# A change to a kernel

A Trainium2 kernel in Tile for eight cores. Each change is traced through the code before it is run; then its result is given, and at the end why.

## The inputs

From the reference program:

~~~python
D_MODEL = 1024
BATCH = 1
SEQ = 512
DEPTH = 1
CHUNK = 64
SUB_CHUNK = 16
HG_DK = 128
HG_HEADS = D_MODEL // HG_DK
HG_DV = D_MODEL // HG_HEADS
HG_FD = HG_HEADS * HG_DK
HG_DI = HG_HEADS * HG_DV
LB_TAIL_LOGIT = 2.0
GM_BLOCK = 128
GM_WIDTH = D_MODEL
GM_GROUPS = 8
GM_CG = GM_WIDTH // GM_GROUPS
D_FF = -(-8 * D_MODEL // (3 * 256)) * 256
IN_WIDTH = 2 * HG_FD + 2 * HG_DI + 2 * GM_WIDTH + 2 * D_MODEL
IN_SPLITS = (HG_FD, 2 * HG_FD, 2 * HG_FD + HG_DI, 2 * HG_FD + 2 * HG_DI,
             2 * HG_FD + 2 * HG_DI + GM_WIDTH, 2 * HG_FD + 2 * HG_DI + 2 * GM_WIDTH,
             2 * HG_FD + 2 * HG_DI + 2 * GM_WIDTH + D_MODEL)
DEEPNORM_ALPHA = (2.0 * DEPTH) ** 0.25
DEEPNORM_BETA = (8.0 * DEPTH) ** -0.25
LN_EPS = 1e-5
RMS_EPS = 1e-6
kernel_name = "hybrid_hgrn2_gmlp_deepnorm_adaln_block"
_first_inputs = setup_float32
_narrow_inputs = setup_float32
~~~

The reference program's inputs, by name, type and shape, before any split over the cores:

~~~text
x: bfloat16 [1, 512, 1024]
c: bfloat16 [1, 1024]
w_ada: bfloat16 [1, 1024, 6144]
b_ada: bfloat16 [1, 6144]
w_in: bfloat16 [1, 1024, 8192]
b_gate: bfloat16 [1, 2, 1024]
hgrn_lb_logits: bfloat16 [2, 1024]
hgrn_norm_w: bfloat16 [1, 128]
w_proj_a: bfloat16 [1, 1024, 1024]
gmlp_ln_w: bfloat16 [1, 1024]
gmlp_ln_b: bfloat16 [1, 1024]
gmlp_ws: bfloat16 [1, 8, 128, 128]
gmlp_bs: bfloat16 [1, 8, 128]
w_proj_b: bfloat16 [1, 1024, 1024]
w_out: bfloat16 [1, 1024, 1024]
ln1_w: bfloat16 [1, 1024]
ln1_b: bfloat16 [1, 1024]
w_ffn_in: bfloat16 [1, 1024, 5632]
w_ffn_out: bfloat16 [1, 2816, 1024]
ln2_w: bfloat16 [1, 1024]
ln2_b: bfloat16 [1, 1024]
~~~

## The kernel

This version passes the check below.

~~~python
from concourse import mybir
import concourse.bass as bass
from concourse.masks import make_identity
BF = mybir.dt.bfloat16
F32 = mybir.dt.float32
OP = mybir.AluOpType
AF = mybir.ActivationFunctionType
ET = mybir.EngineType
AXES = ("core_a", "core_b", "hbm")
GROUPS = [list(range(8))]
ALPHA = 2.0 ** 0.25
LN_EPS = 1e-5
RMS_EPS = 1e-6
LN_HALF = -0.6931471805599453
def input_shard_spec():
    return {
        "x": (None, AXES, None),
        "c": (None, AXES),
        "w_ada": (None, AXES, None),
        "w_ffn_out": (None, AXES, None),
        "w_proj_a": (None, None, AXES),
        "w_proj_b": (None, None, AXES),
        "gmlp_ws": (None, AXES, None, None),
        "gmlp_bs": (None, AXES, None),
        "b_gate": (None, None, AXES),
        "hgrn_lb_logits": (None, AXES),
        "gmlp_ln_w": (None, AXES),
        "gmlp_ln_b": (None, AXES),
    }
def kernel(tc, ins, outs):
    nc = tc.nc
    out = outs[0]
    V, S, G, T = nc.vector, nc.scalar, nc.gpsimd, nc.tensor
    D = nc.sync
    KORD = [0, 4, 1, 5, 2, 6, 3, 7]
    with tc.sbuf_pool(name="sb", bufs=1) as sb, tc.psum_pool(name="ps", bufs=1) as pp:
        TAGS = {"uT": "B", "hu": "B", "h1": "R1", "sf": "R1", "hn": "R2", "lf": "R2", "cu": "R3", "hA": "R3", "yA": "R1", "kv": "K4", "gt": "K4", "grow": "R4", "g2row": "R4"}
        def t(shape, dt, name):
            if name in TAGS:
                return sb.tile(shape, dt, name=name, tag=TAGS[name], bufs=1)
            return sb.tile(shape, dt, name=name)
        def bank(tag, bufs, dt=F32, n=512):
            return pp.tile([128, n], dt, name=tag, tag=tag, bufs=bufs)
        def zb():
            return bank("z", 3)
        def tb_(dt=F32):
            return bank("t", 2, dt, 512 if dt == F32 else 1024)
        def hb():
            return bank("h", 2)
        def sbk():
            return bank("s", 1)
        def after(dma, what, why):
            tc.add_manual_dep(dma.ins, what.ins.name,
                              mybir.DependencyInfo(mybir.DependencyClass.Sync, mybir.DependencyReason.DATA),
                              reason=why)
            return dma
        mp0a = t([128, 8, 16], F32, "mp0a")
        mva = t([128, 8, 16], F32, "mva")
        mp2a = t([128, 8, 24], F32, "mp2a")
        xg = t([128, 2, 8, 256], BF, "xg")
        ogall = t([128, 2, 8, 256], BF, "ogall")
        gmall = t([128, 2, 8, 256], BF, "gmall")
        tr = t([128, 8, 64], BF, "tr")
        hg = t([128, 2, 8, 256], BF, "hg")
        fr = t([128, 2, 8, 256], BF, "fr")
        fin = t([128, 2, 8, 256], BF, "fin")
        dests = [mp0a, mva, mp2a, xg, ogall, gmall, tr, hg, fr, fin]
        with tc.collective(replica_groups=GROUPS, shared_outs=[d[:] for d in dests], sems=17) as cc, \
                tc.manual_schedule(engines={ET.PE, ET.Activation, ET.DVE, ET.Pool, ET.SP}):
            sems = list(cc.sems)
            gates = t([128, 64], F32, "gates")
            ngate = [0]
            def gate():
                ngate[0] += 1
                return G.memset(gates[:, ngate[0]:ngate[0] + 1], 0.0)
            def send(dst, src, kind="gather"):
                r = sems.pop()
                kw = dict(repeat="R p f -> S p R f") if kind == "gather" else dict(rearrange="R p S f -> S p R f")
                inc = cc.remote_dma_broadcast_einops(dst, src, remote_sem=r, **kw)
                cc.wait_inc(r, inc, acquire=[dst])
            lnh = t([128, 1], F32, "lnh")
            V.memset(lnh[:], LN_HALF)
            dum = t([128, 4], F32, "dum")
            S.activation(dum[:, 0:1], lnh[:], AF.Sigmoid)
            xr = t([128, 512], BF, "xr")
            D.dma_start(out=xr[:], in_=ins["x"][0, :, :].rearrange("t (h d) -> h t d", h=2))
            cc_ = t([128, 1], BF, "cc_")
            D.dma_start(out=cc_[:], in_=ins["c"][0, :].rearrange("(p o) -> p o", o=1))
            wada = t([128, 6144], BF, "wada")
            D.dma_start(out=wada[:, 0:2048], in_=ins["w_ada"][0, :, 0:2048])
            pid = D.partition_id()
            win = ins["w_in"][0, :, :].rearrange("(k p) n -> p k n", p=128)
            w = {}
            def load_sec(name, s):
                w[name] = t([128, 8, 128], BF, "w_" + name)
                return D.dma_start(out=w[name][:], in_=win[:, :, bass.ds(pid * 128 + s * 1024, 128)])
            load_sec("f", 1)
            load_sec("q", 0)
            vec = t([56, 128], BF, "vec")
            D.dma_start(out=vec[0:48, :], in_=ins["b_ada"][0, :].rearrange("(k p) -> k p", p=128))
            D.dma_start(out=vec[48:50, :], in_=ins["b_gate"][0, :, :])
            D.dma_start(out=vec[50:52, :], in_=ins["hgrn_lb_logits"][:, :])
            D.dma_start(out=vec[52:53, :], in_=ins["hgrn_norm_w"][:, :])
            D.dma_start(out=vec[53:54, :], in_=ins["gmlp_ln_w"][:, :])
            idf = t([128, 128], F32, "idf")
            make_identity(nc, idf[:])
            mhalf = t([128, 4], F32, "mhalf")
            G.memset(mhalf[:], -0.5)
            fold = t([128, 2, 64], F32, "fold")
            for h in range(2):
                V.tensor_tensor(fold[:, h, :], idf[:, 0:64], idf[:, 64:128], OP.add)
            V.tensor_scalar(fold[:], fold[:], 1.0 / 1024.0, None, OP.mult)
            foldm = fold[:].rearrange("p a b -> p (a b)")
            def pe_warm(n, alloc=tb_):
                pw_ = alloc()
                for _ in range(n):
                    T.matmul(pw_[:], idb[:], warm[:], start=True, stop=True)
            def bn_parts(bsts, nm):
                mv = t([128, 2], F32, nm + "mv")
                V.bn_aggr(mv[:], bsts)
                V.scalar_tensor_tensor(mv[:, 1:2], mv[:, 0:1], mv[:, 0:1], mv[:, 1:2], OP.mult, OP.add)
                return mv[:]
            def fold_stats(parts, nm, fm=None):
                ps = tb_()
                fm = foldm if fm is None else fm
                for i, p in enumerate(parts):
                    T.matmul(ps[:, 0:2], fm, p, start=i == 0, stop=i == len(parts) - 1)
                var = t([128, 1], F32, nm + "var")
                V.tensor_scalar(var[:], ps[:, 0:1], ps[:, 0:1], ps[:, 1:2], OP.mult, OP.subtract)
                V.tensor_scalar(var[:], var[:], -1.0, LN_EPS, OP.mult, OP.add)
                rs = t([128, 1], F32, nm + "rs")
                G.tensor_tensor(rs[:], var[:], mhalf[:, 0:1], OP.pow)
                return ps[:, 0:1], rs[:]
            junk = t([128, 512], BF, "junk")
            junkd = t([128, 512], BF, "junkd")
            def transpose_send(xn, m, r, dst, nm):
                hx = t([128, 512], BF, nm + "x")
                xs = t([128, 512], BF, nm + "s")
                for j in range(2):
                    sl = slice(j * 256, (j + 1) * 256)
                    V.tensor_scalar(hx[:, sl], xn[:, sl], m, r, OP.subtract, OP.mult)
                pts = []
                for j in range(2):
                    pt = tb_(BF)
                    for b in range(2):
                        T.transpose(pt[:, b * 128:(b + 1) * 128], hx[:, (2 * j + b) * 128:(2 * j + b + 1) * 128], idb[:])
                    pts.append(pt)
                V.tensor_copy(xs[:, 0:256], pts[0][:, 0:256])
                send(dst[:, 0, :, :], xs[:, 0:256])
                S.copy(xs[:, 256:512], pts[1][:, 0:256])
                send(dst[:, 1, :, :], xs[:, 256:512])
            def modulate(g, sc, sh, u):
                for kp in range(8):
                    k = KORD[kp]
                    o = u[:, kp, :].rearrange("p (r t) -> p r t", r=8)
                    i = g[:, kp // 4, :, (kp % 4) * 64:(kp % 4) * 64 + 64]
                    if kp in (2, 6):
                        S.activation(o, i, AF.Identity, scale=sc[:, k:k + 1], bias=sh[:, k:k + 1])
                    else:
                        V.tensor_scalar(o, i, sc[:, k:k + 1], sh[:, k:k + 1], OP.mult, OP.add)
            mod = t([128, 48], F32, "mod")
            def mod_send(lo, hi, dst, nm, part=None, alloc=tb_):
                n = hi - lo
                pm = alloc()
                for j in range(lo, hi):
                    T.matmul(pm[:, j - lo:j - lo + 1], wada[:, j * 128:(j + 1) * 128], cond[:], start=True, stop=True)
                if dst is None:
                    V.tensor_copy(part, pm[:, 0:n])
                else:
                    part = t([128, n], F32, nm)
                    cp = (V.tensor_copy if lo == 0 else S.copy)(part[:], pm[:, 0:n])
                    send(dst[:], part[:])
                    return cp
            def mod_fin(lo, hi, src):
                V.tensor_reduce(mod[:, lo:hi], src.rearrange("p r n -> p n r"), mybir.AxisListType.X, OP.add)
                V.tensor_tensor(mod[:, lo:hi], mod[:, lo:hi], vecT[:, lo:hi], OP.add)
            csig = t([128, 1], F32, "csig")
            idb = t([128, 128], BF, "idb")
            V.tensor_copy(idb[:], idf[:])
            warm = t([128, 512], BF, "warm")
            V.memset(warm[:], 0.0)
            xst = t([128, 2], F32, "xst")
            V.tensor_scalar(junkd[:], xr[:], 1.0, 0.0, OP.mult, OP.add, accum_out=xst[:, 0:1])
            S.activation(junk[:], xr[:], AF.Square, accum_out=xst[:, 1:2])
            S.activation(csig[:], cc_[:], AF.Sigmoid)
            cond = t([128, 1], BF, "cond")
            V.tensor_tensor(cond[:], cc_[:], csig[:], OP.mult)
            m0, r0 = fold_stats([xst[:]], "x")
            mod_send(0, 16, mp0a, "mp0")
            pe_warm(1, hb)
            transpose_send(xr, m0, r0, xg, "x")
            gx = gate()
            pe_warm(4, hb)
            foldq = t([128, 4, 32], F32, "foldq")
            V.tensor_tensor(foldq[:], fold[:, 0, 0:32].unsqueeze(1).to_broadcast([128, 4, 32]),
                            fold[:, 0, 32:64].unsqueeze(1).to_broadcast([128, 4, 32]), OP.add)
            foldqm = t([128, 128], F32, "foldqm")
            V.tensor_scalar(foldqm[:], foldq[:].rearrange("p a b -> p (a b)"), 256.0, None, OP.mult)
            foldqs = foldq[:].rearrange("p a b -> p (a b)")
            ones1 = t([1, 128], BF, "ones1")
            V.memset(ones1[:], 1.0)
            rst = t([128, 256], F32, "rst")
            V.memset(rst[:], 0.0)
            V.memset(rst[:].rearrange("p (b i) -> p b i", i=16)[:, :, 0:1], 1.0)
            rsm = t([128, 256], F32, "rsm")
            V.tensor_scalar(rsm[:], rst[:], -1.0, 1.0, OP.mult, OP.add)
            PP = t([128, 8, 5, 4], F32, "PP")
            V.memset(PP[:], 1.0)
            V.tensor_reduce(mod[:, 0:16], mp0a[:].rearrange("p r n -> p n r"), mybir.AxisListType.X, OP.add)
            vecT = t([128, 54], F32, "vecT")
            pv = tb_(BF)
            T.transpose(pv[:, 0:54], vec[0:54, :], idb[0:54, 0:54])
            V.tensor_copy(vecT[:], pv[:, 0:54])
            V.tensor_scalar(vecT[:, 8:16], vecT[:, 8:16], 1.0, None, OP.add)
            V.tensor_tensor(mod[:, 0:16], mod[:, 0:16], vecT[:, 0:16], OP.add)
            pe_warm(2, hb)
            xq = t([128, 2, 256], BF, "xq")
            after(load_sec("u", 4), gx, "x first")
            wiv = t([128, 8, 256], BF, "wiv")
            D.dma_start(out=wiv[:, :, 0:128], in_=win[:, :, bass.ds(pid * 128 + 2 * 1024, 128)])
            D.dma_start(out=wiv[:, :, 128:256], in_=win[:, :, bass.ds(pid * 128 + 5 * 1024, 128)])
            load_sec("g", 3)
            for a in range(2):
                D.dma_start(out=xq[:, a, :], in_=ins["x"][0, a * 32:a * 32 + 32, :].rearrange("t (q d) -> q t d", q=4))
            ws = t([128, 128], BF, "ws")
            D.dma_start(out=ws[:], in_=ins["gmlp_ws"][0, 0, :, :])
            lnb_b = t([128, 128], BF, "lnb_b")
            D.dma_start(out=lnb_b[:], in_=ins["gmlp_ln_b"][0, :].partition_broadcast(128))
            bs_b = t([1, 128], BF, "bs_b")
            D.dma_start(out=bs_b[:], in_=ins["gmlp_bs"][0, :, :])
            D.dma_start(out=wada[:, 2048:3072], in_=ins["w_ada"][0, :, 2048:3072])
            load_sec("ga", 6)
            load_sec("gb", 7)
            wpa = t([128, 8, 128], BF, "wpa")
            D.dma_start(out=wpa[:], in_=ins["w_proj_a"][0, :, :].rearrange("(k p) n -> p k n", p=128))
            rows = {}
            def load_row(n):
                rows[n] = t([128, 256], BF, n)
                return D.dma_start(out=rows[n][:], in_=ins[n][0, :].rearrange("(q d) -> q d", q=4)
                            .unsqueeze(1).to_broadcast([4, 32, 256]))
            wpb = t([128, 8, 128], BF, "wpb")
            wpv = ins["w_proj_b"][0, :, :].rearrange("(k p) n -> p k n", p=128)
            D.dma_start(out=wpb[:, 0:4, :], in_=wpv[:, 0:4, :])
            mask = t([128, 64], BF, "mask")
            G.memset(mask[:], 1.0)
            G.affine_select(out=mask[:], in_=mask[:], pattern=[[1, 64]], compare_op=OP.is_ge, fill=0.0,
                            base=64, channel_multiplier=-1)
            G.affine_select(out=mask[0:64, :], in_=mask[0:64, :], pattern=[[1, 64]], compare_op=OP.is_ge, fill=0.0,
                            base=0, channel_multiplier=-1)
            kv = t([128, 4, 8, 64], BF, "kv")
            G.memset(kv[:], 0.0)
            sels = {}
            for lo, n in ((16, 24), (40, 48)):
                sels[lo] = t([48, 8, 128], BF, "sel%d" % lo)
                G.tensor_copy(sels[lo][0:n, :, :], idb[0:n, lo:lo + 8].unsqueeze(2).to_broadcast([n, 8, 128]))
            ax = t([128, 2, 256], F32, "ax")
            uT = t([128, 8, 512], BF, "uT")
            modulate(xg, mod[:, 8:16], mod[:, 0:8], uT)
            V.tensor_scalar(vecT[:, 32:40], vecT[:, 32:40], 1.0, None, OP.add)
            lbd = t([128, 1], F32, "lbd")
            V.tensor_tensor(lbd[:], vecT[:, 50:51], vecT[:, 51:52], OP.subtract)
            lb = t([128, 1], F32, "lb")
            S.activation(lb[:], lbd[:], AF.Sigmoid)
            omlb = t([128, 1], F32, "omlb")
            V.tensor_scalar(omlb[:], lb[:], -1.0, 1.0, OP.mult, OP.add)
            nomlb = t([128, 1], F32, "nomlb")
            V.tensor_scalar(nomlb[:], lb[:], 1.0, -1.0, OP.mult, OP.add)
            nwh = t([128, 1], F32, "nwh")
            V.tensor_scalar(nwh[:], vecT[:, 52:53], 0.5, None, OP.mult)
            bgh = t([128, 2], F32, "bgh")
            V.tensor_scalar(bgh[:], vecT[:, 48:50], 0.5, None, OP.mult)
            lnw = vecT[:, 53:54]
            def proj_mm(z, wt, kps):
                for kp in kps:
                    T.matmul(z[:], wt[:, KORD[kp], :], uT[:, kp, :], start=kp == 0, stop=kp == 7)
            def proj(wt):
                z = zb()
                proj_mm(z, wt, range(8))
                return z
            zf = zb()
            zq = zb()
            proj_mm(zf, w["f"], range(0, 4))
            proj_mm(zq, w["q"], range(0, 4))
            proj_mm(zf, w["f"], range(4, 8))
            proj_mm(zq, w["q"], range(4, 8))
            sf = t([128, 512], F32, "sf")
            S.activation(sf[:], zf[:], AF.Sigmoid)
            S.preload_act_table_set("natural_log_exp_and_others")
            HF = [slice(0, 256), slice(256, 512)]
            cu = t([128, 512], F32, "cu")
            lf = t([128, 512], F32, "lf")
            kk = t([128, 512], BF, "kk")
            iL = t([128, 512], BF, "iL")
            thq = t([128, 512], BF, "thq")
            Lt = cu[:].rearrange("p (c i s) -> p c i s", c=8, i=4)[:, :, :, 15]
            def decay(h):
                V.tensor_tensor_scan(cu[:, HF[h]], rst[:], sf[:, HF[h]], 1.0, OP.max, OP.mult)
            V.tensor_scalar(sf[:], sf[:], omlb[:], lb[:], OP.mult, OP.add)
            decay(0)
            V.tensor_scalar(kk[:], sf[:], -1.0, 1.0, OP.mult, OP.add)
            for h in range(2):
                S.activation(lf[:, HF[h]], sf[:, HF[h]], AF.Ln)
            for h in range(2):
                V.tensor_tensor_scan(lf[:, HF[h]], rsm[:], lf[:, HF[h]], 0.0, OP.mult, OP.add)
                S.activation(iL[:, HF[h]], lf[:, HF[h]], AF.Exp, scale=-1.0)
            q = t([128, 512], BF, "q")
            kU = t([128, 512], BF, "kU")
            ql = t([128, 512], BF, "ql")
            qC = t([128, 512], BF, "qC")
            kvd = kv[:].rearrange("p i c (j s) -> p i c j s", j=4)
            def v4(tile, h):
                return tile[:, HF[h]].rearrange("p (c j s) -> p c j s", c=4, j=4)
            def kside(h):
                cs = slice(4 * h, 4 * h + 4)
                for i in range(4):
                    V.tensor_tensor(PP[:, cs, i + 1, 0:i + 1], PP[:, cs, i, 0:i + 1],
                                    Lt[:, cs, i:i + 1].to_broadcast([128, 4, i + 1]), OP.mult)
                    V.tensor_tensor(kvd[:, i, cs, i, :], v4(kk, h)[:, :, i, :], v4(iL, h)[:, :, i, :], OP.mult)
                for j in range(3):
                    G.tensor_tensor(kvd[:, 3, cs, j, :], kvd[:, j, cs, j, :],
                                    PP[:, cs, 3, j:j + 1].to_broadcast([128, 4, 16]), OP.mult)
            def qside(h):
                cs = slice(4 * h, 4 * h + 4)
                for i in (2, 1):
                    for j in range(i):
                        V.tensor_tensor(kvd[:, i, cs, j, :], kvd[:, j, cs, j, :],
                                        PP[:, cs, i, j:j + 1].to_broadcast([128, 4, 16]), OP.mult)
            def qpart(h, which=(0, 1)):
                if which in (0, (0, 1)):
                    V.scalar_tensor_tensor(q[:, HF[h]], thq[:, HF[h]], 1.0, zq[:, HF[h]], OP.add, OP.mult)
                if which in (1, (0, 1)):
                    V.scalar_tensor_tensor(ql[:, HF[h]], q[:, HF[h]], 0.5, cu[:, HF[h]], OP.mult, OP.mult)
            def kUside(h):
                cs = slice(4 * h, 4 * h + 4)
                for j in range(4):
                    G.tensor_tensor(v4(kU, h)[:, :, j, :], kvd[:, j, cs, j, :],
                                    PP[:, cs, 4, j:j + 1].to_broadcast([128, 4, 16]), OP.mult)
            def qCside(h):
                V.tensor_tensor(v4(qC, h), v4(ql, h),
                                PP[:, 4 * h:4 * h + 4, 0:4, 0:1].to_broadcast([128, 4, 4, 16]), OP.mult)
            vtok = t([128, 4, 128], BF, "vtok")
            vg = t([128, 4, 128], BF, "vg")
            vst = t([128, 16], F32, "vst")
            ziv = []
            def iv(hh, aa=(0, 1)):
                if aa[0] == 0:
                    ziv.append((zb() if hh == 0 else hb())[:].rearrange("p (a n) -> p a n", a=2))
                for a in aa:
                    tt = hh * 2 + a
                    for kp in range(8):
                        T.matmul(ziv[hh][:, a, :], uT[:, kp, tt * 128:(tt + 1) * 128], wiv[:, KORD[kp], :],
                                 start=kp == 0, stop=kp == 7)
            psc = {}
            A = t([128, 4, 128], BF, "A")
            G.memset(A[:], 0.0)
            zer = t([128, 128], BF, "zer")
            G.memset(zer[:], 0.0)
            kUT = t([128, 4, 128], BF, "kUT")
            def scores(h, m=True):
                p = psc[h] = sbk()
                for c in range(4 * h, 4 * h + 4):
                    o = (c % 2) * 64
                    b = (c % 4) // 2
                    for i in range(4):
                        T.matmul(p[o:o + 64, b * 64 + 16 * i:b * 64 + 16 * i + 16], kv[:, i, c, :],
                                 ql[:, c * 64 + 16 * i:c * 64 + 16 * i + 16], start=True, stop=True)
                if m:
                    scores_mask(h)
            def scores_mask(h):
                p = psc[h]
                for o in (0, 64):
                    V.tensor_tensor(A[o:o + 64, 2 * h:2 * h + 2, o:o + 64],
                                    p[o:o + 64, 0:128].rearrange("p (b m) -> p b m", b=2),
                                    mask[o:o + 64, :].unsqueeze(1).to_broadcast([64, 2, 64]), OP.mult)
            pks = {}
            def kU_T(h, c=True):
                pk = pks[h] = tb_(BF)
                for b in range(2):
                    T.transpose(pk[:, b * 128:(b + 1) * 128], kU[:, (2 * h + b) * 128:(2 * h + b + 1) * 128], idb[:])
                if c:
                    kU_Tc(h)
            def kU_Tc(h):
                pk = pks[h]
                V.tensor_copy(kUT[:, 2 * h:2 * h + 2, :], pk[:, 0:256].rearrange("p (b n) -> p b n", b=2))
            Sb = [None] * 8
            Sf = [None] * 8
            Us = {}
            def states_mm(h):
                pe_, po_ = hb(), (zb() if h == 0 else tb_())
                last = 4 if h == 0 else 3
                U = [(pe_ if i % 2 == 0 else po_)[:, (i // 2) * 128:(i // 2) * 128 + 128] for i in range(last)]
                Us[h] = U
                for i in range(last):
                    n = 4 * h + i
                    o = (n % 2) * 64
                    T.matmul(U[i], kUT[o:o + 64, n // 2, :], vtok[o:o + 64, n // 2, :],
                             start=True, stop=True)
            def states_chain(h, idx):
                U = Us[h]
                for i in idx:
                    n = 4 * h + i
                    Sf[n] = t([128, 128], F32, "Sf%d" % n)
                    Sb[n] = t([128, 128], BF, "Sb%d" % n)
                    if n == 0:
                        V.tensor_copy(Sf[0][:], U[0])
                    else:
                        V.scalar_tensor_tensor(Sf[n][:], Sf[n - 1][:], PP[:, n, 4, 0:1], U[i],
                                               OP.mult, OP.add)
                    S.copy(Sb[n][:], Sf[n][:])
            pos = {}
            def outs_(h, mid=None):
                po = hb() if h == 0 else sbk()
                pos[h] = po
                for b in range(2):
                    reg = po[:, b * 128:b * 128 + 128]
                    T.matmul(reg, A[:, 2 * h + b, :], vtok[:, 2 * h + b, :], start=True, stop=False)
                    if mid and b == 1:
                        mid()
                    for c in range(4 * h + 2 * b, 4 * h + 2 * b + 2):
                        o = (c % 2) * 64
                        T.matmul(reg[o:o + 64, :], qC[:, c * 64:(c + 1) * 64], Sb[c - 1][:] if c else zer[:],
                                 start=False, stop=True)
            oss = t([128, 4], F32, "oss")
            orr = t([128, 4], F32, "orr")
            on = t([128, 512], BF, "on")
            og = t([128, 512], BF, "og")
            gate_t = t([128, 512], BF, "gate_t")
            def rms_sq(h):
                for b in range(2):
                    S.activation(junk[:, 0:128], pos[h][:, b * 128:(b + 1) * 128], AF.Square,
                                 accum_out=oss[:, 2 * h + b:2 * h + b + 1])
            def rms_pow(h):
                s2 = slice(2 * h, 2 * h + 2)
                V.tensor_scalar(oss[:, s2], oss[:, s2], 1.0 / 128.0, RMS_EPS, OP.mult, OP.add)
                G.tensor_tensor(orr[:, s2], oss[:, s2], mhalf[:, 0:2], OP.pow)
            def rms_on(h):
                for b in range(2):
                    n = 2 * h + b
                    V.tensor_scalar(on[:, n * 128:(n + 1) * 128], pos[h][:, b * 128:(b + 1) * 128],
                                    orr[:, n:n + 1], None, OP.mult)
            def og_send(h, mid=None):
                pot = tb_(BF)
                for b in range(2):
                    if mid and b == 1:
                        mid()
                    T.transpose(pot[:, b * 128:(b + 1) * 128], on[:, (2 * h + b) * 128:(2 * h + b + 1) * 128], idb[:])
                V.scalar_tensor_tensor(og[:, HF[h]], pot[:, 0:256], nwh[:], gate_t[:, HF[h]], OP.mult, OP.mult)
                send(ogall[:, h, :, :], og[:, HF[h]])
            zu = proj(w["u"])
            S.activation(dum[:, 2:3], lnh[:], AF.Gelu)
            kside(0)
            qside(0)
            kUside(0)
            decay(1)
            G.memset(ws[0:64, 64:128], 0.0)
            def gelu_v(hh, mid=None):
                S.copy(vtok[:, hh * 2:hh * 2 + 2, :], ziv[hh][:, :, 0:128])
                if mid:
                    mid()
                for tt in (2 * hh, 2 * hh + 1):
                    S.activation(vg[:, tt, :], ziv[hh][:, tt % 2, 128:256], AF.Gelu, accum_out=vst[:, tt:tt + 1])
                    last = S.activation(junk[:, 0:128], vg[:, tt, :], AF.Square, accum_out=vst[:, 4 + tt:5 + tt])
                return last
            def row_parts(lo, n, f, alloc=tb_):
                pmt = alloc()
                T.transpose(pmt[0:n, 0:128], mod[:, 0:n], idf[:])
                modT = t([48, 128], BF, "modT%d" % lo)
                V.tensor_scalar(modT[0:n, :], pmt[0:n, 0:128], f, None, OP.mult)
                return modT
            def row_half(row, modT, lo, n, h, alloc=tb_, copy=True):
                pg = alloc()
                for b in range(4):
                    T.matmul(pg[:, b * 128:(b + 1) * 128], sels[lo][0:n, h * 4 + b, :], modT[0:n, :],
                             start=True, stop=True)
                if copy:
                    S.copy(row[:, h * 512:(h + 1) * 512], pg[:])
                return pg
            iv(0)
            iv(1, (0,))
            kside(1)
            kUside(1)
            qside(1)
            kU_T(0)
            iv(1, (1,))
            ug = t([128, 512], BF, "ug")
            def thq_():
                for h in range(2):
                    S.activation(thq[:, HF[h]], zq[:, HF[h]], AF.Tanh, scale=0.5)
            gelu_v(0, thq_)
            S.activation(ug[:], zu[:], AF.Gelu)
            qpart(0, 0)
            qpart(1, 0)
            qpart(0, 1)
            states_mm(0)
            scores(0, False)
            mod_send(16, 24, None, "mp1", vst[:, 8:16])
            gvl = gelu_v(1)
            send(mva[:], vst[:])
            states_chain(0, (0,))
            scores_mask(0)
            kU_T(1, False)
            zg = zb()
            proj_mm(zg, w["g"], range(0, 4))
            qpart(1, 1)
            scores(1, False)
            zga = zb()
            proj_mm(zga, w["ga"], range(0, 1))
            states_chain(0, (1,))
            kU_Tc(1)
            states_mm(1)
            qCside(0)
            states_chain(0, (2,))
            qCside(1)
            states_chain(0, (3,))
            pw = tb_(BF)
            T.transpose(pw[:, 0:128], ws[:], idb[:])
            wsT = t([128, 128], BF, "wsT")
            S.copy(wsT[:], pw[:, 0:128])
            proj_mm(zga, w["ga"], range(1, 2))
            outs_(0)
            scores_mask(1)
            G.tensor_scalar(ax[:], xq[:], ALPHA, None, OP.mult)
            proj_mm(zg, w["g"], range(4, 8))
            states_chain(1, (0,))
            rms_sq(0)
            vt = t([128, 8], F32, "vt")
            V.tensor_reduce(vt[:], mva[:, :, 0:8].rearrange("p r n -> p n r"), mybir.AxisListType.X, OP.add)
            states_chain(1, (1,))
            V.tensor_scalar(vt[:], vt[:], 1.0 / 1024.0, None, OP.mult)
            states_chain(1, (2,))
            V.tensor_scalar(oss[:, 0:2], oss[:, 0:2], 1.0 / 128.0, RMS_EPS, OP.mult, OP.add)
            G.tensor_tensor(orr[:, 0:2], oss[:, 0:2], mhalf[:, 0:2], OP.pow)
            vm2 = t([128, 4], F32, "vm2")
            V.tensor_tensor(vm2[:], vt[:, 0:4], vt[:, 0:4], OP.mult)
            V.tensor_reduce(mod[:, 16:24], mva[:, :, 8:16].rearrange("p r n -> p n r"), mybir.AxisListType.X, OP.add)
            V.tensor_tensor(vm2[:], vt[:, 4:8], vm2[:], OP.subtract)
            V.tensor_tensor(mod[:, 16:24], mod[:, 16:24], vecT[:, 16:24], OP.add)
            vrs = t([128, 4], F32, "vrs")
            V.tensor_scalar(vm2[:], vm2[:], LN_EPS, None, OP.add)
            G.tensor_tensor(vrs[:], vm2[:], mhalf[:], OP.pow)
            thg = t([128, 512], BF, "thg")
            S.activation(thg[:], zg[:], AF.Tanh, scale=0.5)
            outs_(1, lambda: proj_mm(zga, w["ga"], range(2, 3)))
            V.scalar_tensor_tensor(gate_t[:], thg[:], 1.0, zg[:], OP.add, OP.mult)
            def rms_on_s(h):
                for b in range(2):
                    n = 2 * h + b
                    S.mul(on[:, n * 128:(n + 1) * 128], pos[h][:, b * 128:(b + 1) * 128], orr[:, n:n + 1])
            rms_on_s(0)
            rms_sq(1)
            pb = tb_()
            T.matmul(pb[:, 0:128], lnb_b[:], wsT[:], start=True, stop=False)
            T.matmul(pb[:, 0:128], ones1[:], bs_b[:], start=False, stop=True)
            hB = t([128, 128], F32, "hB")
            proj_mm(zga, w["ga"], range(3, 5))
            S.copy(hB[:], pb[:, 0:128])
            og_send(0)
            rms_pow(1)
            proj_mm(zga, w["ga"], range(5, 8))
            zgb = zb()
            vn = t([128, 4, 128], BF, "vn")
            psv = hb()
            for tt in range(4):
                V.tensor_scalar(vn[:, tt, :], vg[:, tt, :], vt[:, tt:tt + 1], vrs[:, tt:tt + 1], OP.subtract, OP.mult)
            rms_on_s(1)
            def sv(tt):
                T.matmul(psv[:, tt * 128:(tt + 1) * 128], vn[:, tt, :], wsT[:], start=True, stop=True)
            t1 = t([128, 4, 128], BF, "t1")
            gm = t([128, 512], BF, "gm")
            def t1_(h):
                V.scalar_tensor_tensor(t1[:, 2 * h:2 * h + 2, :],
                                       psv[:, HF[h]].rearrange("p (a n) -> p a n", a=2), lnw,
                                       hB[:].unsqueeze(1).to_broadcast([128, 2, 128]), OP.mult, OP.add)
            def gm_(h):
                r = V.tensor_tensor(gm[:, HF[h]], t1[:, 2 * h:2 * h + 2, :].rearrange("p a n -> p (a n)"),
                                    ug[:, HF[h]], OP.mult)
                send(gmall[:, h, :, :], gm[:, HF[h]])
                return r
            proj_mm(zgb, w["gb"], range(0, 1))
            sv(0)
            sv(1)
            pmt = tb_()
            T.transpose(pmt[0:24, 0:128], mod[:, 0:24], idf[:])
            t1_(0)
            gm_(0)
            modT16 = t([48, 128], BF, "modT16")
            V.tensor_scalar(modT16[0:24, :], pmt[0:24, 0:128], 0.5, None, OP.mult)
            proj_mm(zgb, w["gb"], range(1, 3))
            og_send(1)
            sv(2)
            sv(3)
            t1_(1)
            gmi = gm_(1)
            proj_mm(zgb, w["gb"], range(3, 4))
            g1row = t([128, 1024], BF, "grow")
            row_half(g1row, modT16, 16, 24, 0)
            proj_mm(zgb, w["gb"], range(4, 5))
            row_half(g1row, modT16, 16, 24, 1)
            ga = t([128, 512], BF, "ga")
            S.activation(ga[:], zga[:], AF.Tanh, scale=0.5, bias=bgh[:, 0:1])
            proj_mm(zgb, w["gb"], range(5, 8))
            gb = t([128, 512], BF, "gb")
            S.activation(gb[:], zgb[:], AF.Tanh, scale=0.5, bias=bgh[:, 1:2])
            S.activation(dum[:, 1:2], mhalf[:, 0:1], AF.Sqrt, scale=-1.0)
            epsb = t([128, 1], F32, "epsb")
            G.memset(epsb[:], LN_EPS)
            wout = t([128, 8, 1024], BF, "wout")
            wov = ins["w_out"][0, :, :].rearrange("(k p) n -> p k n", p=128)
            after(D.dma_start(out=wpb[:, 4:8, :], in_=wpv[:, 4:8, :]), gvl, "exchange first")
            for k in range(8):
                d = D.dma_start(out=wout[:, k, :], in_=wov[:, k, :])
                if k == 5:
                    after(d, gmi, "exchange first")
            def scale_wout(k, e=V):
                e.tensor_tensor(wout[:, k, :], wout[:, k, :], g1row[:], OP.mult)
            ta = t([128, 512], BF, "ta")
            tb = t([128, 512], BF, "tb")
            tm = t([128, 8, 64], BF, "tm")
            tmf = tm[:].rearrange("p a b -> p (a b)")
            for k in range(4):
                scale_wout(k)
            scale_wout(4, G)
            pyas = [zb(), zb()]
            pybs = [hb(), hb()]
            for h in range(2):
                for py, wt, src, gt_, to in ((pyas[h], wpa, ogall, ga, ta), (pybs[h], wpb, gmall, gb, tb)):
                    for k in range(8):
                        T.matmul(py[:, 0:256], wt[:, k, :], src[:, h, k, :], start=k == 0, stop=k == 7)
                    V.scalar_tensor_tensor(to[:, HF[h]], gt_[:, HF[h]], 1.0, py[:, 0:256], OP.add, OP.mult)
                tmi = V.tensor_tensor(tmf[:, HF[h]], ta[:, HF[h]], tb[:, HF[h]], OP.add)
            send(tr[:], tm[:], "a2a")
            for k in (5, 6, 7):
                scale_wout(k)
            wfi = ins["w_ffn_in"][0, :, :].rearrange("(k p) n -> p k n", p=128)
            wab = t([128, 8, 704], BF, "wab")
            load_row("ln1_w")
            load_row("ln1_b")
            wfo = t([128, 3, 1024], BF, "wfo")
            after(D.dma_start(out=wada[:, 3072:6144], in_=ins["w_ada"][0, :, 3072:6144]), tmi, "mix first")
            D.dma_start(out=wab[:, :, 0:352], in_=wfi[:, :, bass.ds(pid * 352, 352)])
            QS = [slice(q * 32, q * 32 + 32) for q in range(4)]
            QC = [slice(q * 256, q * 256 + 256) for q in range(4)]
            def fold_mm(part, fm):
                ps = tb_()
                T.matmul(ps[:, 0:2], fm, part, start=True, stop=True)
                return ps
            def fold_var(ps, nm, root=True):
                var = t([128, 1], F32, nm + "var")
                V.tensor_scalar(var[:], ps[:, 0:1], ps[:, 0:1], ps[:, 1:2], OP.mult, OP.subtract)
                if root:
                    sd = t([128, 1], F32, nm + "sd")
                    S.activation(sd[:], var[:], AF.Sqrt, scale=-1.0, bias=epsb[:])
                    return sd
                V.tensor_scalar(var[:], var[:], -1.0, LN_EPS, OP.mult, OP.add)
                rs = t([128, 1], F32, nm + "rs")
                G.tensor_tensor(rs[:], var[:], mhalf[:, 0:1], OP.pow)
                return rs[:]
            def rcp(sd):
                V.reciprocal(sd[:], sd[:])
                return sd[:]
            pmx = [zb(), hb()]
            for a in range(2):
                T.matmul(pmx[a][:, 0:256], idf[:], ax[:, a, :], start=True, stop=False)
            pe_warm(2, sbk)
            for a in range(2):
                for k in range(8):
                    for q in range(4):
                        T.matmul(pmx[a][QS[q], 0:256], tr[:, k, a * 32:a * 32 + 32], wout[:, k, QC[q]],
                                 start=False, stop=k == 7)
            hbn = t([128, 2, 6], F32, "hbn")
            hA = t([128, 2, 256], F32, "hA")
            hn = t([128, 2, 256], F32, "hn")
            hst = t([128, 2, 2], F32, "hst")
            mv = [t([128, 2], F32, "mv%d" % a) for a in range(2)]
            f1 = [None, None]
            r1 = [None, None]
            def bn_a(a, src):
                V.bn_stats(hbn[:, a, :], src)
            def bn_b(a):
                V.bn_aggr(mv[a][:], hbn[:, a:a + 1, :])
            def bn_c(a):
                V.scalar_tensor_tensor(mv[a][:, 1:2], mv[a][:, 0:1], mv[a][:, 0:1], mv[a][:, 1:2], OP.mult, OP.add)
            def ln1_a(a):
                V.scalar_tensor_tensor(hA[:, a, :], pmx[a][:, 0:256], f1[a][:, 0:1], rows["ln1_w"][:],
                                       OP.subtract, OP.mult)
            def ln1_b(a):
                V.scalar_tensor_tensor(hn[:, a, :], hA[:, a, :], r1[a], rows["ln1_b"][:], OP.mult, OP.add,
                                       accum_out=hst[:, a, 0:1])
                S.activation(junk[:, 0:256], hn[:, a, :], AF.Square, accum_out=hst[:, a, 1:2])
            bn_a(0, pmx[0][:, 0:256])
            bn_b(0)
            bn_c(0)
            f1[0] = fold_mm(mv[0][:], foldqm[:])
            pe_warm(3, sbk)
            bn_a(1, pmx[1][:, 0:256])
            r1[0] = fold_var(f1[0], "h1a")
            bn_b(1)
            ln1_a(0)
            bn_c(1)
            mp2i = mod_send(24, 48, mp2a, "mp2", alloc=sbk)
            f1[1] = fold_mm(mv[1][:], foldqm[:])
            after(D.dma_start(out=wab[:, :, 352:704], in_=wfi[:, :, bass.ds(pid * 352 + 2816, 352)]), mp2i, "exchange first")
            r1[0] = rcp(r1[0])
            ln1_b(0)
            r1[1] = fold_var(f1[1], "h1b")
            ln1_a(1)
            r1[1] = rcp(r1[1])
            f2 = [fold_mm(hst[:, 0, :], foldqs), None]
            r2 = [fold_var(f2[0], "h2a"), None]
            pe_warm(5, sbk)
            ln1_b(1)
            hx = t([128, 2, 256], BF, "hx")
            hs = t([128, 2, 256], BF, "hs")
            def u2_x(a):
                V.tensor_scalar(hx[:, a, :], hn[:, a, :], f2[a][:, 0:1], rcp(r2[a]), OP.subtract, OP.mult)
                pt = tb_(BF)
                for b in range(2):
                    T.transpose(pt[:, b * 128:(b + 1) * 128], hx[:, a, b * 128:(b + 1) * 128], idb[:])
                return pt
            def scale_wfo(m, e=V):
                n = 128 if m < 2 else 96
                e.tensor_tensor(wfo[0:n, m, :], wfo[0:n, m, :], g2row[0:n, :], OP.mult)
            pt = u2_x(0)
            f2[1] = fold_mm(hst[:, 1, :], foldqs)
            mod_fin(24, 48, mp2a[:])
            hsi = S.copy(hs[:, 0, :], pt[:, 0:256])
            send(hg[:, 0, :, :], hs[:, 0, :])
            after(D.dma_start(out=wfo[:, 0, :], in_=ins["w_ffn_out"][0, 32:160, :]), hsi, "exchange first")
            r2[1] = fold_var(f2[1], "h2b")
            pe_warm(3, sbk)
            pt = u2_x(1)
            hsi = V.tensor_copy(hs[:, 1, :], pt[:, 0:256])
            send(hg[:, 1, :, :], hs[:, 1, :])
            after(D.dma_start(out=wfo[:, 1, :], in_=ins["w_ffn_out"][0, 160:288, :]), hsi, "exchange first")
            D.dma_start(out=wfo[0:64, 2, :], in_=ins["w_ffn_out"][0, 288:352, :])
            D.dma_start(out=wfo[64:96, 2, :], in_=ins["w_ffn_out"][0, 0:32, :])
            load_row("ln2_w")
            load_row("ln2_b")
            modT40 = row_parts(40, 48, 1.0, zb)
            pe_warm(2, sbk)
            g2row = t([128, 1024], BF, "g2row")
            pg2 = row_half(g2row, modT40, 40, 48, 0, zb, False)
            ha = t([128, 2, 256], F32, "ha")
            G.tensor_scalar(ha[:], hn[:], ALPHA, None, OP.mult)
            hu = t([128, 2, 8, 256], BF, "hu")
            gt = t([128, 2, 3, 256], BF, "gt")
            fp = t([128, 2, 8, 256], BF, "fp")
            def modulate2(a, ks=range(8)):
                for k in ks:
                    o = hu[:, a, k, :].rearrange("p (r t) -> p r t", r=8)
                    i = hg[:, a, :, (k % 2) * 128 + (k // 2) * 32:(k % 2) * 128 + (k // 2) * 32 + 32]
                    if k in (2, 4, 7):
                        S.activation(o, i, AF.Identity, scale=mod[:, 32 + k:33 + k], bias=mod[:, 24 + k:25 + k])
                    else:
                        V.tensor_scalar(o, i, mod[:, 32 + k:33 + k], mod[:, 24 + k:25 + k], OP.mult, OP.add)
            def in_mm(pz, i, a, m, k):
                c = i * 352 + 32 + m * 128
                T.matmul(pz[:, 0:256], wab[:, k, c:c + 128], hu[:, a, k, :], start=k == 0, stop=k == 7)
            def in_act(a, m, acc):
                sl = sb.tile([128, 256], BF, name="sl", bufs=2)
                S.activation(sl[:], acc[0][:, 0:256], AF.Silu)
                V.tensor_tensor(gt[:, a, m, :], acc[1][:, 0:256], sl[:], OP.mult)
            def ffn_in(a, m):
                acc = (zb(), hb())
                for i in range(2):
                    for k in range(8):
                        in_mm(acc[i], i, a, m, k)
                in_act(a, m, acc)
            def ffn_in2(a):
                px, py = zb(), sbk()
                for k in range(8):
                    for lo, hi, c in ((0, 32, 288), (32, 64, 320), (64, 96, 352), (96, 128, 0)):
                        T.matmul(px[lo:hi, 0:256], wab[:, k, c:c + hi - lo], hu[:, a, k, :], start=k == 0, stop=k == 7)
                for k in range(8):
                    for lo in (0, 1):
                        T.matmul(py[lo * 64:lo * 64 + 64, 0:128], wab[:, k, 640:704],
                                 hu[:, a, k, lo * 128:lo * 128 + 128], start=k == 0, stop=k == 7)
                sl = sb.tile([128, 256], BF, name="sl", bufs=2)
                sm = t([128, 256], BF, "sm%d" % a)
                S.activation(sm[64:96, :], px[96:128, 0:256], AF.Silu)
                S.activation(sl[0:64, 0:128], px[0:64, 0:128], AF.Silu)
                S.activation(sl[64:128, 0:128], px[0:64, 128:256], AF.Silu)
                V.tensor_tensor(gt[64:96, a, 2, :], px[64:96, 0:256], sm[64:96, :], OP.mult)
                for lo in (0, 1):
                    V.tensor_tensor(gt[0:64, a, 2, lo * 128:lo * 128 + 128], py[lo * 64:lo * 64 + 64, 0:128],
                                    sl[lo * 64:lo * 64 + 64, 0:128], OP.mult)
            def ffo(pf, a, s, ms):
                for m in ms:
                    n = 128 if m < 2 else 96
                    for q in range(4):
                        T.matmul(pf[QS[q], (s % 2) * 256:(s % 2) * 256 + 256],
                                 gt[0:n, a, m, s * 32:s * 32 + 32], wfo[0:n, m, QC[q]], start=m == 0, stop=m == 2)
            def ffn_out(a):
                banks = [zb(), hb(), zb(), hb()]
                for ms in ((0, 1), (2,)):
                    for i in range(4):
                        ffo(banks[i], a, 2 * i, ms)
                for i in range(4):
                    ffo(banks[i], a, 2 * i + 1, (0, 1, 2))
                    eng = V.tensor_copy if i % 2 == 0 else S.copy
                    last = eng(fp[:, a, 2 * i:2 * i + 2, :], banks[i][:].rearrange("p (a n) -> p a n", a=2))
                send(fr[:, a, :, :], fp[:, a, :, :], "a2a")
                return last
            yA = t([128, 2, 256], F32, "yA")
            yo = t([128, 2, 256], BF, "yo")
            psF = [None, None]
            fs = t([128, 256], F32, "fs")
            def fin_sum_v(j):
                c = slice(j * 128, j * 128 + 128)
                V.tensor_reduce(fs[:, c], fr[:, 0, :, c].rearrange("p r n -> p n r"), mybir.AxisListType.X, OP.add)
            def fin_stats_v():
                V.tensor_tensor(fs[:], fs[:], ha[:, 0, :], OP.add)
                psF[0] = fs
                bn_a(0, fs[:])
                bn_b(0)
                bn_c(0)
            def fin_sum(a, alloc, n):
                psF[a] = alloc()
                T.matmul(psF[a][:, 0:256], idf[:], ha[:, a, :], start=True, stop=False)
                pe_warm(n, hb)
                for r in range(8):
                    T.matmul(psF[a][:, 0:256], idb[:], fr[:, a, r, :], start=False, stop=r == 7)
                bn_a(a, psF[a][:, 0:256])
                bn_b(a)
                bn_c(a)
            def fin_norm(a):
                f3 = fold_mm(mv[a][:], foldqm[:])
                r3 = fold_var(f3, "y%d" % a, a == 1)
                V.scalar_tensor_tensor(yA[:, a, :], psF[a][:, 0:256], f3[:, 0:1], rows["ln2_w"][:], OP.subtract, OP.mult)
                V.scalar_tensor_tensor(yo[:, a, :], yA[:, a, :], rcp(r3) if a else r3, rows["ln2_b"][:], OP.mult, OP.add)
                for ps in ((slice(0, 128),) if a == 0 else (slice(0, 64), slice(64, 128))):
                    send(fin[ps, a, :, :], yo[ps, a, :])
            def store(a, gate_on=None):
                for q in range(4):
                    d = D.dma_start(out=out[0, :, QC[q]].rearrange("(r a t) d -> a t r d", r=8, a=2)[a],
                                    in_=fin[QS[q], a, :, :])
                    if gate_on is not None and q == 0:
                        after(d, gate_on, "exchange first")
            modulate2(0)
            S.copy(g2row[:, 0:512], pg2[:])
            S.activation(dum[:, 3:4], lnh[:], AF.Silu)
            acc0 = (zb(), hb())
            acc1 = (zb(), hb())
            for k in range(8):
                for m, acc in enumerate((acc0, acc1)):
                    for i in range(2):
                        in_mm(acc[i], i, 0, m, k)
                if k == 2:
                    row_half(g2row, modT40, 40, 48, 1)
                    scale_wfo(2, G)
                    scale_wfo(0)
                    scale_wfo(1)
            in_act(0, 0, acc0)
            in_act(0, 1, acc1)
            modulate2(1, (0, 1, 3))
            ffn_in2(0)
            modulate2(1, (2, 4, 5, 6, 7))
            ffn_out(0)
            ffn_in(1, 0)
            fin_sum_v(0)
            ffn_in(1, 1)
            fin_sum_v(1)
            ffn_in2(1)
            fin_stats_v()
            last = ffn_out(1)
            S.activation(dum[:, 0:1], mhalf[:, 0:1], AF.Sqrt, scale=-1.0)
            fin_norm(0)
            store(0, last)
            fin_sum(1, zb, 4)
            fin_norm(1)
            store(1)
~~~

## The check

Each version is built for the chip and then run in the instruction-level simulator with its race detector on. The run must end, and the outputs must be finite and agree with the reference within bounds. A version can fail by a data race, a semaphore race, a deadlock, NaN or inf, wrong values, a read of memory that it has not written, or a refusal by the build. The simulator fills memory that was never written with NaN and refuses most reads of bytes that still belong to an earlier tile. Tile gives a tile its slot at its first write; tiles of one tag take their slots in the order in which the code first writes them, while other ready work may be reordered; a deadlock over slots is found when the kernel is built.

## Change 1, to the kernel above

~~~diff
--- before.py
+++ after.py
@@ -65,7 +65,7 @@
         fr = t([128, 2, 8, 256], BF, "fr")
         fin = t([128, 2, 8, 256], BF, "fin")
         dests = [mp0a, mva, mp2a, xg, ogall, gmall, tr, hg, fr, fin]
-        with tc.collective(replica_groups=GROUPS, shared_outs=[d[:] for d in dests], sems=17) as cc, \
+        with tc.collective(replica_groups=GROUPS, shared_outs=[d[:] for d in dests], sems=19) as cc, \
                 tc.manual_schedule(engines={ET.PE, ET.Activation, ET.DVE, ET.Pool, ET.SP}):
             sems = list(cc.sems)
             gates = t([128, 64], F32, "gates")
@@ -788,17 +788,22 @@
                 for m in ms:
                     n = 128 if m < 2 else 96
                     for q in range(4):
-                        T.matmul(pf[QS[q], (s % 2) * 256:(s % 2) * 256 + 256],
+                        o = 0 if s == 7 else (s % 2) * 256
+                    T.matmul(pf[QS[q], o:o + 256],
                                  gt[0:n, a, m, s * 32:s * 32 + 32], wfo[0:n, m, QC[q]], start=m == 0, stop=m == 2)
             def ffn_out(a):
                 banks = [zb(), hb(), zb(), hb()]
                 for ms in ((0, 1), (2,)):
                     for i in range(4):
                         ffo(banks[i], a, 2 * i, ms)
-                for i in range(4):
+                for i in range(3):
                     ffo(banks[i], a, 2 * i + 1, (0, 1, 2))
                     eng = V.tensor_copy if i % 2 == 0 else S.copy
-                    last = eng(fp[:, a, 2 * i:2 * i + 2, :], banks[i][:].rearrange("p (a n) -> p a n", a=2))
+                    eng(fp[:, a, 2 * i:2 * i + 2, :], banks[i][:].rearrange("p (a n) -> p a n", a=2))
+                b7 = sbk()
+                ffo(b7, a, 7, (0, 1, 2))
+                S.copy(fp[:, a, 6, :], banks[3][:, 0:256])
+                last = S.copy(fp[:, a, 7, :], b7[:, 0:256])
                 send(fr[:, a, :, :], fp[:, a, :, :], "a2a")
                 return last
             yA = t([128, 2, 256], F32, "yA")
@@ -828,7 +833,7 @@
                 r3 = fold_var(f3, "y%d" % a, a == 1)
                 V.scalar_tensor_tensor(yA[:, a, :], psF[a][:, 0:256], f3[:, 0:1], rows["ln2_w"][:], OP.subtract, OP.mult)
                 V.scalar_tensor_tensor(yo[:, a, :], yA[:, a, :], rcp(r3) if a else r3, rows["ln2_b"][:], OP.mult, OP.add)
-                for ps in ((slice(0, 128),) if a == 0 else (slice(0, 64), slice(64, 128))):
+                for ps in ((slice(0, 128),) if a == 0 else QS):
                     send(fin[ps, a, :, :], yo[ps, a, :])
             def store(a, gate_on=None):
                 for q in range(4):
~~~

### Trace

1. The diff, hunk by hunk.
   - `sems=17` becomes `sems=19`: the number of remote semaphores in `sems`, popped once per `send`.
   - `ffo`: a local `o` is set inside `for q in range(4):`, and `T.matmul(pf[QS[q], o:o + 256], ...` moves one indentation level left. This touches the PSUM output partitions, the output columns and the slices `wfo[0:n, m, QC[q]]`.
   - `ffn_out`: the odd-slice loop shrinks to `range(3)`. Slice 7 goes to `b7 = sbk()` (tag "s", one buffer). Two `S.copy` calls write `fp[:, a, 6, :]` and `fp[:, a, 7, :]`.
   - `fin_norm`: for `a == 1` the send is cut into four blocks of 32 partitions, `QS`, instead of two of 64.

2. Do the semaphores suffice? The sends are: `mp0a` 1, `xg` 2 (3), `mva` 1 (4), `ogall` 2 (6), `gmall` 2 (8), `tr` 1 (9), `mp2a` 1 (10), `hg` 2 (12), `fr` 2 (14), `fin` for a=0 1 (15). `mod_send(16, 24, None, ...)` takes the `dst is None` branch and pops none. The old a=1 took 2, giving 17. The new a=1 takes 4, giving 19. The count agrees, so each send keeps its own semaphore and none is popped from an empty list.

3. Do the four sends of `fin` cover what `store(1)` reads? They write `fin[QS[q], 1, :, :]` for 0:32, 32:64, 64:96 and 96:128, from `yo[QS[q], 1, :]`. `yo[:, 1, :]` is written on all 128 partitions by the preceding `V.scalar_tensor_tensor`. `store(1)` reads `fin[QS[q], a, :, :]`, the same four blocks, and each send is followed by `cc.wait_inc(r, inc, acquire=[dst])` on its own block. The blocks are disjoint and the stores match them one to one.

4. Now `ffo`. The new body is:
   `for q in range(4):`
   `    o = 0 if s == 7 else (s % 2) * 256`
   `T.matmul(pf[QS[q], o:o + 256], ...`
   The `T.matmul` line stands at the indentation of the `for q` line, so it belongs to the `for m in ms:` body and not to the q loop. Its continuation line is inside the parentheses and does not affect indentation. This is valid Python.
   Run by hand with s=0, m=0: q takes 0, 1, 2, 3 and sets `o = 0` each time. After the loop q is 3, and one matmul is issued, to `pf[96:128, 0:256]`, from `gt[0:128, a, 0, 0:32]` and `wfo[0:128, 0, 768:1024]`.
   With s=3, m=1: `o` is 256, and one matmul goes to `pf[96:128, 256:512]`.
   With s=7, m=2: n is 96, `o` is 0, and one matmul goes to `pf[96:128, 0:256]`.
   No trip ever writes partitions 0:96.

5. Operand legality of what remains: the stationary operand has 32 columns, the output has 32 partitions starting at 96, and the moving operand has 256 columns, half a bank in fp32. The 96-partition contraction for m=2 starts at partition 0. These are the forms the kernel had for q=3, and 96 is one of the start partitions the Trainium skill's TensorE page allows for an output (0/32/64/96). The build has no visible operand to refuse here.

6. Accumulation within the quadrant: for `banks[0]`, s=0 m=0 starts the left half, then m=1, then m=2 after the other banks have had theirs, and then s=1 starts the right half with m=0. The left group is finished by then. The Trainium skill's PSUM page says a `first_mm` clears bits but not data, so the finished left half at partitions 96:128 survives. For slice 7 the `b7` bank holds only columns 0:256. No accumulation fault arises in the quadrant that is written.

7. What do the evacuations read? For i=0: `eng(fp[:, a, 0:2, :], banks[0][:].rearrange("p (a n) -> p a n", a=2))`, with `eng = V.tensor_copy`. It reads all 128 partitions and all 512 columns of `banks[0]`. Step 4 showed that only partitions 96:128 of that tile are written. Does anything else write `banks[0][0:96, :]`? `banks = [zb(), hb(), zb(), hb()]` makes fresh tiles, used only in `ffo` and in these copies. There is no memset and no other matmul on them. So 96 of 128 partitions are read without this tile having written them.

8. What do those bytes hold? Tag "z" has three banks, reused throughout: `zf`, `zq`, `zu`, and, shortly before `ffn_out(0)`, `acc0[0]`, `acc1[0]` and `px` of `ffn_in2(0)`. These wrote all 128 partitions in columns 0:256, and earlier tiles such as `zf` filled columns up to 512. The slot's partitions 0:96 therefore still belong to an earlier tile, and the simulator refuses such a read rather than returning the stale value. The same holds for `banks[1]` (tag "h", read by `S.copy`) and `banks[2]`, and for `banks[3][:, 0:256]` and `b7[:, 0:256]`.

9. Could the slot or order of `b7` deadlock before that? Tag "s" has one buffer. Before `b7` comes `py` of `ffn_in2(0)`, whose last readers are the two `V.tensor_tensor` calls into `gt[0:64, a, 2, ...]`. These depend on `px`, `sl` and `py` only. Slice 7 itself needs `gt[..., 2, ...]`, whose partitions 0:64 those calls produce. After `b7`, `py` of `ffn_in2(1)` needs `last = S.copy(fp[:, a, 7, :], b7[:, 0:256])`, which precedes it and waits for the `b7` matmuls. No cycle is found. For the "z" and "h" banks, the first writes follow the order of the calls, and `acc0`, `acc1` and `px` are consumed before the four banks are needed.

10. Does `fp` get full coverage? The loop writes slices 0:2, 2:4 and 4:6; the two copies write 6 and 7. All eight slices are written before `send(fr[:, a, :, :], fp[:, a, :, :], "a2a")`. `store(0, last)` uses the slice 7 copy of `ffn_out(1)`, which exists as a returned instruction. This hunk alone holds up.

11. Weighing. The semaphore count, the four sends, `b7` and the `fp` coverage all close. The fault is the dedented `T.matmul`: three of four quadrants of every FFN output bank are never written by their tile. It happens on every schedule and first at the evacuation of the banks in `ffn_out(0)`, before wrong values could reach `out`. Were the read let through, the values would be wrong (F), but the refused read of an earlier tile's bytes comes first. Forecast: a read of memory still holding another tile's data.

Verdict before the run: it reads memory that it has not written, or goes out of bounds (chance of passing: 2 in 100).

### Result

The version read memory that it had not written, or went out of bounds.

~~~text
concourse.bass_interp.WorkerFailure: Worker process crashed during simulation: 1 (exit code 1), 2 (exit code 1), 3 (exit code 1), 4 (exit code 1), 6 (exit code 1), 8 (exit code 1)
Worker 1 raised RuntimeError: Attempt to read data for psum tensor h_1089 (id: 64) accessed memory that's potentially conflicting with
- h_621 (line 43, id: 31)
- h_972 (line 43, id: 57)
~~~

## Trying a fix

Steps 4, 7 and 8 found this fault: the dedented `T.matmul` runs only for q=3, so partitions 0:96 of each bank stay unwritten. The message names `h_1089`, a tile from `hb()`, whose read conflicts with the earlier `h_621` and `h_972`; it is likely `banks[1]` or `banks[3]` of `ffn_out(0)`.

~~~diff
--- before.py
+++ after.py
@@ -790,5 +790,5 @@
                     for q in range(4):
                         o = 0 if s == 7 else (s % 2) * 256
-                    T.matmul(pf[QS[q], o:o + 256],
+                        T.matmul(pf[QS[q], o:o + 256],
                                  gt[0:n, a, m, s * 32:s * 32 + 32], wfo[0:n, m, QC[q]], start=m == 0, stop=m == 2)
             def ffn_out(a):
~~~

With the matmul back in the q loop, all four quadrants of the four banks and of `b7` are written before the copies read them. Slice 7 fills `b7` columns 0:256, and `banks[3]` is read only in columns 0:256. What remains is the risk that the first fault hid: 19 semaphores, and four sends of 32 partitions into one `fin` tile, whose pieces the build or the detector might treat differently. Tag "s" shows no cycle. A pass is likely. Chance of passing: 82 in 100.

The patched version passed the check.

The run confirms that one matmul per quadrant, issued inside the q loop, cures the fault; the patched version was not run on a chip. It gives up no part of the change: `sems=19`, the four `QS` sends and `b7` stay. They passed together with the patch, and no run tested any of them alone. Clearing the banks first would only hide the three missing column blocks, so the loop is the place to mend.

## Why change 1 failed

The deciding rule comes from the stated check: most reads of bytes that still belong to an earlier tile are refused, those of the evacuating copies here among them. Before change 1 the matmul stood inside `for q in range(4):`, and so all four quadrants were written before each evacuation.

A chip would be harmed too (not run): it would send old PSUM contents in 96 of 128 partitions as FFN partial sums, and three of four column blocks would never be computed.

The trace in hindsight. The forecast was right. Step 4 decided it, by reading the dedent and running the loop with q left at 3; steps 7 and 8 carried it to the full-partition reads and the refusal. The message names an "h" tile, which step 8 included beside the "z" banks. The patched version keeps `sems=19`, the four `QS` sends and `b7`; it passed, so nothing in the simulator speaks against steps 2, 3, 9 and 10.

To carry over. When a line is added inside a loop around a matmul, check the indentation of the matmul itself, then compare the partitions and columns written over all trips with the partitions and columns that the evacuating copy reads.
